# A change to a kernel

A Trainium2 kernel in raw Bass. Each change is traced through the code before it is run; then its result is given, and at the end why.

## The inputs

From the reference program:

~~~python
D_MODEL = 1024
BATCH = 1
SEQ = 512
DEPTH = 1
D_MIX = D_MODEL
CONV_CH = D_MIX // 2
CONV_WIDTH = 31
FOX_HEADS = 8
FOX_HEAD_DIM = 64
FOX_WIDTH = FOX_HEADS * FOX_HEAD_DIM
Q_BLOCK = 128
N_MEM = 256
MEM_HEADS = 4
MEM_HEAD_DIM = 128
MEM_INNER = MEM_HEADS * MEM_HEAD_DIM
D_FF = 4 * D_MODEL
EPS = 1e-6
NEG_INF = -1e30
IN_COLS = 2 * CONV_CH + 3 * FOX_WIDTH + FOX_HEADS
DEPTH_2 = 2
N_MIXERS = 2
N_MLA_LAYERS = (DEPTH_2 + 1) // N_MIXERS
N_HYENA_LAYERS = DEPTH_2 // N_MIXERS
MLA_HEADS = 8
QK_NOPE_DIM = 128
QK_ROPE_DIM = 64
V_HEAD_DIM = 128
Q_LORA_RANK = 384
KV_LORA_RANK = 256
MLA_IN_DIM = Q_LORA_RANK + KV_LORA_RANK + QK_ROPE_DIM
ROPE_THETA = 10000.0
HYENA_ORDER = 2
HYENA_EMB_DIM = 33
HYENA_FILTER_WIDTH = 64
HYENA_FAST_DECAY = 0.3
HYENA_SLOW_DECAY = 1.5
HYENA_TARGET = 1e-2
SHORT_CONV_WIDTH = 3
D_FF_2 = 2816
FFN_CONV_WIDTH = 3
NORM_EPS = 1e-5
RMS_EPS = 1e-6
DEEPNORM_ALPHA = (2.0 * DEPTH_2) ** 0.25
DEEPNORM_BETA = (8.0 * DEPTH_2) ** -0.25
def setup_inputs(seed=0):
    out = dict(first_inputs(seed))
    for name, value in second_inputs(seed + 1).items():
        if name != "x":
            out[name + "_2"] = value
    return out
def setup_inputs(seed=0):
    import zlib
    import numpy as np
    out = dict(_drawn_inputs(seed))
    spreads = {}
    factors = {'mla_g_q_2': 8.0,
     'mla_g_kv_2': 8.0,
     'hy_freq_2': 4.566,
     'hy_d_bias_2': 4.884,
     'ln1_b_2': 2.675}
    for name, (base, spread) in spreads.items():
        noise = np.random.default_rng([zlib.crc32(name.encode()), seed]).standard_normal(out[name].shape)
        drawn = base * np.exp(spread * noise) if base else spread * noise
        out[name] = __import__('jax').numpy.asarray(drawn.astype(out[name].dtype))
    for name, factor in factors.items():
        out[name] = (out[name] * factor).astype(out[name].dtype)
    return out
~~~

## The kernel

This version passes the check below. Parts that the changes do not touch are left out, as marked.

~~~python
from contextlib import ExitStack
import numpy as np
import concourse.bass as bass
from concourse import mybir
F = mybir.dt.float32
R = mybir.dt.float32r
I32 = mybir.dt.int32
ALU = mybir.AluOpType
ACT = mybir.ActivationFunctionType
AX = mybir.AxisListType.X
S = 512
D = 1024
ALPHA = float(np.float32((2.0 * 2) ** 0.25))
MAGIC = 12582912.0
TWO_PI = 6.283185307179586
# ... lines 16 to 21 stand in the diff
MLA_SCALE = float(192.0 ** -0.5)
ROOT_D = 1.0 / 32
# ... lines 24 to 31 left out
POFF, _at = {}, 0
for _n, _w in PCOLS:
    POFF[_n] = _at
# ... lines 35 to 43 stand in the diff
    *[("w_mq", i, 2048) for i in range(2)], *[("w_mo", i, 2048) for i in range(2)],
# ... lines 45 to 52 left out
for _o in range(2):
    CHUNKS += [("dft_z", 0, 2048), ("dft_i", 0, 2048)]
CHUNKS += [("hy_o", i, 2048) for i in range(4)]
CHUNKS += [("up2_1", i, 2048) for i in range(22)] + [("down2_1", i, 2048) for i in range(11)]
CH = {}
# ... lines 58 to 64 stand in the diff
        return self
QUIET = Quiet()
class Values:
# ... lines 68 to 71 left out
    def up(self, sem, *names, by=1):
        n = self.count[id(sem)] = self.count.get(id(sem), 0) + by
        for name in names:
            self.value[name] = (sem, n)
        return sem, by
    def now(self, sem):
        return sem, self.count.get(id(sem), 0)
    def at(self, *name):
        if not self.final:
            return None, 0
        return self.value[name]
class Lane:
    def __init__(self, eng):
        self.eng, self.passed = eng, {}
    def wait_ge(self, sem, value):
        if self.eng is None or self.passed.get(id(sem), 0) >= value:
            return
        self.eng.wait_ge(sem, value)
        self.passed[id(sem)] = value
# ... lines 91 to 96 left out
    def mm3(self, out, lh, ll, rh, rl, start, stop, shared=False):
        self.mm(out, ll, rh, start, False, shared)
        self.mm(out, lh, rl, False, False, shared)
        return self.mm(out, lh, rh, False, stop, shared)
    def turn(self, out, src, ident):
        return QUIET if self.eng is None else self.eng.transpose(out, src, ident)
    def act(self, out, src, fn, scale=1.0, bias=0.0, total=None):
        if self.eng is None:
            return QUIET
        if total is not None:
            return self.eng.activation(out, src, fn, bias=bias, scale=scale, accum_out=total)
        if fn == ACT.Copy:
            return self.eng.activation(out, src, fn, scale=scale)
        return self.eng.activation(out, src, fn, scale=scale, bias=bias)
    def copy(self, out, src, scale=1.0):
        return self.act(out, src, ACT.Copy, scale)
    def tt(self, out, a, b, op):
        return QUIET if self.eng is None else self.eng.tensor_tensor(out, a, b, op)
    def ts(self, out, a, s1, s2, o1, o2=None):
        if self.eng is None:
            return QUIET
        if s2 is None:
            return self.eng.tensor_scalar(out, a, s1, None, o1)
        return self.eng.tensor_scalar(out, a, s1, s2, o1, o2)
    def stt(self, out, a, s, b, o1, o2):
        if self.eng is None:
            return QUIET
        return self.eng.scalar_tensor_tensor(out=out, in0=a, scalar=s, in1=b, op0=o1, op1=o2)
    def low(self, out, src, high):
        return self.tt(out, src, high.bitcast(F), ALU.subtract)
# ... lines 127 to 132 left out
    def cast(self, out, src):
        return QUIET if self.eng is None else self.eng.tensor_copy(out, src)
    def dma(self, dst, src):
        return QUIET if self.eng is None else self.eng.dma_start(dst, src)
class Ring:
    def __init__(self, n):
        self.n, self.order, self.slot, self.before = n, [], {}, {}
# ... lines 140 to 142 left out
        self.before[name] = self.order[k - self.n] if k >= self.n else None
# ... lines 144 to 195 left out
def build(nc, t):
    es = ExitStack()
    BASE = 16512
    def sb(name, kb, shape, dt=F):
        return nc.alloc_sbuf_tensor_at(name, shape, dt, offset=BASE + int(kb * 1024))
    def sem(name):
        return es.enter_context(nc.semaphore(name))
    with es:
        psum = [es.enter_context(nc.psum_tensor(f"ps{i}", [128, 512], F)) for i in range(8)]
        acc, act_tile, dve_tile, pool_tile = sem("acc"), sem("act_tile"), sem("dve_tile"), sem("pool_tile")
        w_high, w_low, w_low2 = sem("w_high"), sem("w_low"), sem("w_low2")
        w_land = [sem(f"w_land{i}") for i in range(2)]
        kd_stored = [sem(f"kd_stored{i}") for i in range(16)]
# ... lines 209 to 215 stand in the diff
        V = Values()
        up, at, now = V.up, V.at, V.now
        ring = temporaries()
        bank_of, earlier = {}, {}
        X = sb("X", 0, [128, 8, 512])
# ... lines 221 to 223 left out
        PAR = sb("PAR", 72, [128, NPC])
        IDT = sb("IDT", 75, [128, 128])
        ONE = sb("ONE", 75.5, [128, 128])
        IDR = sb("IDR", 76, [128, 128], R)
        MKR = sb("MKR", 76.5, [128, 128], R)
        SM = sb("SM", 77, [128, 256])
        TMP = [sb(f"TMP{i}", 78 + 2 * i, [128, 512]) for i in range(6)]
        RS, DG = TMP[4], TMP[5]
        A = 90
        FW = sb("FW", A, [64, 4096])
        WPH = sb("WPH", A + 16, [64, 2048], R)
        WPL = sb("WPL", A + 24, [64, 2048], R)
        HPH = sb("HPH", A + 32, [128, 2, 4, 1024], R)
        HPL = sb("HPL", A + 64, [128, 2, 4, 1024], R)
# ... lines 238 to 244 stand in the diff
        QH = sb("QH", A + 32, [128, 4, 512], R)
# ... lines 246 to 325 left out
        def par(name, i=0, p=slice(0, 128)):
            c = POFF[name] + i
            return PAR[p, c:c + 1]
        def bank(*group):
            return psum[bank_of[group]]
        def tmp(*name):
            return TMP[ring.slot[name]]
        def blk(i):
            return slice(128 * i, 128 * i + 128)
# ... lines 335 to 341 stand in the diff
        def turned(j):
            return slice((0, 512, 896)[j], (512, 896, 1280)[j])
        def tensor_program(pe):
            turn, held, tenant, begun = [0], set(), [None] * 8, set()
            def open_bank(*group, hold=False):
# ... lines 347 to 366 left out
            def chunk(n):
                pe.wait_ge(*at("w_high", n))
                pe.wait_ge(*at("w_low", n))
                if n in SHARED:
                    pe.wait_ge(*at("w_low2", n))
                return WH[n % 2], WL[n % 2]
# ... lines 373 to 399 left out
            def gemm(group, chunks, KT, MT, operand, need, after=None, between=None, base=0, head=True):
                def step(ps, m, k, wh, wl):
                    col = (k * MT + m) * 128
                    pe.wait_ge(*at(*need(k)))
                    return pe.mm3(ps[:], wh[:, col:col + 128], wl[:, col:col + 128], *operand(k), k == 0, k == KT - 1)
                for c, n in enumerate(chunks):
                    wh, wl = chunk(n)
# ... lines 407 to 418 left out
                    else:
                        for m in range(MT):
                            g = base + c * MT + m
                            ps = open_bank(group, g)
                            for k in range(KT):
                                ins = step(ps, m, k, wh, wl)
                            ins.then_inc(*up(acc, (group, g), *[("w_used", n)] * (m == MT - 1)))
                            if after:
# ... lines 427 to 435 stand in the diff
                if l == 0:
                    pe.wait_ge(*at("zf"))
                    lhs, rhs = SM[0:33, 0:64], TMP[1][0:33, :]
                else:
                    pe.wait_ge(*at("sin", l - 1))
                    lhs, rhs = SM[0:64, 64 * l:64 * l + 64], TMP[0 if l == 1 else 3][0:64, :]
                pe.mm(ps[0:64, :], lhs, rhs, True, True).then_inc(*up(acc, ("mlp", l)))
            def make_h(sgn, o, c, rb):
                for q in (rb, 2 + rb):
                    ps = open_bank("h", sgn, o, q, c)
                    pe.wait_ge(*at("fh3"))
                    pe.wait_ge(*at("wp", sgn, o, c))
# ... lines 448 to 492 stand in the diff
                if n == 0:
                    ps = open_bank("ft_")
                    pe.wait_ge(*at("fs_"))
# ... lines 496 to 501 stand in the diff
            ps = open_bank("cum")
            pe.wait_ge(*at("lf"))
            pe.wait_ge(*at("tri"))
            for k in range(4):
                ins = pe.mm(ps[0:8, 128 * k:512], SM[:, 128 + 8 * k:136 + 8 * k], DG[:, 0:512 - 128 * k], k == 0, k == 3)
            ins.then_inc(*up(acc, ("cum",)))
            gemm("ag", CH["win_ag"][2:4], 8, 2, feat, lambda k: ("hn", 0, k), base=4, head=False)
            vb = [open_bank("v", b) for b in range(4)]
            for c, n in enumerate(CH["win_v"]):
                wh, wl = chunk(n)
# ... lines 512 to 520 left out
            def qk_tile(n):
                if n >= 8:
                    return
                wh, wl = chunk(CH["win_qk"][n // 2])
                ps = open_bank("qk", n)
                for k in range(8):
                    col = (2 * k + n % 2) * 128
# ... lines 528 to 810 left out
            for o in range(2):
                n = CH["dft_z"][o]
                wh, wl = chunk(n)
                for m in range(4):
                    for part in range(2):
                        odd = 2 * (part ^ (m // 2))
                        for c in range(2):
                            ps = open_bank("zf", o, m, part, c)
                            for kt in range(2):
                                col = kt * 1024 + 256 * m + 128 * part
# ... lines 821 to 827 left out
                wh, wl = chunk(n)
                def istep(m, k):
                    part, mf = k % 2, k // 2
                    h = part ^ (mf // 2)
                    col = 256 * (4 * part + mf)
# ... lines 833 to 852 left out
        def scalar_program(act):
            done = [0]
            def weights(n):
                while done[0] <= min(n, len(CHUNKS) - 1):
                    i = done[0]
                    done[0] += 1
                    cols, s = CHUNKS[i][2], i % 2
                    act.wait_ge(*at("w_land", i))
                    if i >= 2:
                        act.wait_ge(*at("w_used", i - 2))
                    act.copy(WH[s][:, 0:cols], W32[s][:, 0:cols]).then_inc(*up(w_high, ("w_high", i)))
            def out(*names):
# ... lines 865 to 885 stand in the diff
                    act.wait_ge(*at("ht", sgn, o, q, c))
                    if o == 1:
                        act.wait_ge(*at("sp", 0, "s" if sgn else "c", 3, c))
                        if sgn == 0:
                            act.wait_ge(*at("sp", 0, "x", 0, c))
                    high(HPH[:, sgn, q, half(c)], bank("h", sgn, o, q, c)[:], ("hp", sgn, o, q, c))
# ... lines 892 to 950 stand in the diff
                    *out(("root", *sums), ("free", *sums)))
            def roots_next():
# ... lines 953 to 962 stand in the diff
            act.wait_ge(*now(act_tile))
            act.act(e1, e1, ACT.Exp, -1.0).then_inc(*out())
            act.wait_ge(*now(act_tile))
            act.act(e1, e1, ACT.Ln, 1.0, par("one")).then_inc(*out(("ln",)))
            def gate(j):
# ... lines 968 to 976 stand in the diff
            act.wait_ge(*now(act_tile))
# ... lines 978 to 988 stand in the diff
                act.act(VH[:, b, :], bank("v", b)[:], ACT.Identity, SM[:, 4 + b:5 + b]).then_inc(*out(("vv", b, "hi")))
# ... lines 990 to 1043 left out
            for h in range(8):
# ... lines 1045 to 1055 left out
                if h == 7:
                    for j in range(4):
# ... lines 1058 to 1060 left out
                        act.wait_ge(*now(act_tile))
# ... lines 1062 to 1064 left out
                if h == 4:
                    act.wait_ge(*at("mem"))
                    act.act(MSQ[:], MX[:], ACT.Square, ROOT_D).then_inc(*out(("msq",)))
                if h == 5:
                    for j in range(4):
# ... lines 1070 to 1076 stand in the diff
                        act.wait_ge(*at("fo", 6))
                        high(HMH[k], tmp("mn", k)[:, 0:256], ("hm", k))
            mem_k_high(1)
            def y_out(s, name, Y, group, n, *need):
# ... lines 1081 to 1083 left out
                act.copy(Y[:, n, :], bank(group, n)[:]).then_inc(*out(("y", s, n)))
# ... lines 1085 to 1357 left out
        def vector_program(dve):
            taps = [0]
            def out(*names):
                return up(dve_tile, *names)
            def weights(n):
                cols, s = CHUNKS[n][2], n % 2
                h = cols // 2
                dve.wait_ge(*at("w_high", n))
                dve.low(WL[s][:, h:cols], W32[s][:, h:cols], WH[s][:, h:cols]).then_inc(*up(w_low2, ("w_low2", n)))
            def low(dst, src, hi, name, *names):
                dve.wait_ge(*at(*name, "hi"))
                dve.low(dst, src, hi).then_inc(*out(name, *names))
# ... lines 1370 to 1372 left out
            def inverse(sums, slot, names, nb=4):
# ... lines 1374 to 1382 stand in the diff
                dve.ts(kq, arg, 1.0 / TWO_PI, MAGIC, ALU.mult, ALU.add).then_inc(*out())
                dve.wait_ge(*now(dve_tile))
                dve.ts(kq, kq, MAGIC, None, ALU.subtract).then_inc(*out())
                for c in (C1, C2, C3):
                    dve.wait_ge(*now(dve_tile))
                    dve.stt(arg, kq, -c, arg, ALU.mult, ALU.add).then_inc(*out())
# ... lines 1389 to 1400 stand in the diff
                dve.wait_ge(*at("dec"))
                dve.tt(TMP[n % 2][:], bank("h", sgn, o, rb, c)[:], DEC[:, rb, half(c)], ALU.mult).then_inc(*out())
            def h_mirror(n):
                sgn, o, c, rb = UNITS[n]
                b = bank("h", sgn, o, 2 + rb, c)
                dve.wait_ge(*at("h", sgn, o, 2 + rb, c))
                dve.tt(b[:], b[:], DEC[:, 2 + rb, half(c)], ALU.mult).then_inc(*out(("hd", n)))
            def h_sum(n):
                sgn, o, c, rb = UNITS[n]
                dve.wait_ge(*at("hd", n))
                dve.tt(bank("h", sgn, o, rb, c)[:], TMP[n % 2][:], bank("h", sgn, o, 2 + rb, c)[:], ALU.add).then_inc(
                    *out(("ht", sgn, o, rb, c)))
            def h_difference(n):
                sgn, o, c, rb = UNITS[n]
                b = bank("h", sgn, o, 2 + rb, c)
                dve.tt(b[:], TMP[n % 2][:], b[:], ALU.subtract).then_inc(
                    *out(("ht", sgn, o, 2 + rb, c), *[("tf", "fa", n % 2)] * (n >= 14)))
            def h_low(n, d):
                sgn, o, c, rb = UNITS[n]
# ... lines 1420 to 1430 stand in the diff
            for n in range(17):
# ... lines 1432 to 1434 left out
                    h_decay(n)
                if n:
# ... lines 1437 to 1456 stand in the diff
            dve.tt(FZ[:], bank("f")[0:8, :], RS[0:8, :], ALU.mult).then_inc(*out(("fs_",), ("free", "f")))
            dve.wait_ge(*at("ft_"))
# ... lines 1459 to 1464 stand in the diff
            dve.wait_ge(*at("ln"))
            dve.tt(SM[:, 128:160], SM[:, 96:128], SM[:, 64:96], ALU.subtract).then_inc(*out(("lf",)))
# ... lines 1467 to 1838 left out
            for o in range(2):
                for m in range(4):
                    for c in range(2):
# ... lines 1842 to 1858 left out
                        dve.tt(q[3], pi[:], kr2, ALU.mult).then_inc(
                            *out(("yi", o, m, c), ("free", "zf", o, m, 1, c), *[("kbu", o, m)] * c))
# ... lines 1861 to 1863 left out
                    y_low(o, k)
# ... lines 1865 to 1870 stand in the diff
                        dve.wait_ge(*at("z2", 0, m))
                    dve.stt(v1, v1, db, ps[:, 0:256], ALU.mult, ALU.add).then_inc(*out())
                    dve.stt(v2, v2, db, ps[:, 0:256], ALU.mult, ALU.add).then_inc(*out())
                    dve.wait_ge(*now(dve_tile))
                    dve.tt(v1, v1, ps[:, 256:512], ALU.add).then_inc(*out())
                    dve.tt(v2, v2, ps[:, 256:512], ALU.subtract).then_inc(*out(("zv", o, m), ("free", "zi", o, m)))
                    if m % 2 == 0:
                        dve.wait_ge(*now(dve_tile))
# ... lines 1879 to 1888 left out
            hy_low(7)
# ... lines 1890 to 1896 stand in the diff
        def pool_program(pool):
            done = [0]
            def weights(n):
                while done[0] <= min(n, len(CHUNKS) - 1):
# ... lines 1901 to 1909 left out
            def out(*names):
                return up(pool_tile, *names)
            def wp(sgn, o, c):
                c0 = 2048 * o + 512 * c
# ... lines 1914 to 1921 stand in the diff
                q = 1024 * sgn + 512 * c
                pool.wait_ge(*at("wp", sgn, o, c, "hi"))
                pool.low(WPL[:, q:q + 512], filter_sum(sgn, o, c), WPH[:, q:q + 512]).then_inc(
                    *out(("wp", sgn, o, c), *[("tf", "fw", c)] * (sgn and o)))
            wp(0, 0, 0)
# ... lines 1927 to 1949 stand in the diff
                        pool.wait_ge(*at(*name, k - 1))
                    pool.wait_ge(*at(*need, 0))
                    pool.wait_ge(*at(*need, k))
# ... lines 1953 to 1974 stand in the diff
                if q > 1:
                    pool.wait_ge(*at("msum", q))
            for j in range(1, 4):
                pool.wait_ge(*at("tap", j, 30))
                if j > 1:
# ... lines 1980 to 1986 stand in the diff
            def squares(s, name, start, end):
                add_up(DG[:], lambda n: tmp(name, n)[:], min(end, 6), ("ysq", s), ("yacc", s), (name,), start)
            def post(s, Y):
                for k in range(2, 8):
                    pool.wait_ge(*at("yn", s, k))
                    pool.tt(X[:, k, :], X[:, k, :], Y[:, k, :], ALU.add).then_inc(*out(("xr", s, k)))
# ... lines 1993 to 2077 left out
        def sync_program(sp):
            def load(name, dst, src):
                sp.dma(dst, src).then_inc(*up(land[name], (name,), by=16))
            def weights(*chunks):
                for n in chunks:
                    name, i, cols = CHUNKS[n]
                    if n >= 2:
                        sp.wait_ge(*at("w_high", n - 2))
                        sp.wait_ge(*at("w_low", n - 2))
                        if n - 2 in SHARED:
                            sp.wait_ge(*at("w_low2", n - 2))
                    sp.dma(W32[n % 2][:, 0:cols], t[name][i]).then_inc(*up(w_land[n % 2], ("w_land", n), by=16))
            turn = [0]
            def store_kd(o, row, nm):
# ... lines 2092 to 2125 stand in the diff
            sp.wait_ge(*at("nlo"))
            sp.wait_ge(*at("qa"))
            sp.wait_ge(*at("ka"))
            for q, (dst, src, row) in enumerate([(QA, CHI, 0), (QA, CLO, 1), (KA, NHI, 2), (KA, NLO, 3)]):
# ... lines 2130 to 2146 stand in the diff
                if o:
                    sp.wait_ge(*at("kbu", 0, 0))
# ... lines 2149 to 2155 stand in the diff
                    elif o:
                        sp.wait_ge(*at("kbu", 0, m + 2))
                    else:
                        sp.wait_ge(*at("xs"))
                    for k in range(36):
                        sp.wait_ge(*at("kd", k))
# ... lines 2162 to 2172 stand in the diff
            for k in range(8):
# ... lines 2174 to 2194 left out
def layout(v):
    f32 = np.float32
    o = {}
    def cut(w, kt, mt):
        K, M = w.shape
        n = M // (128 * mt)
        return np.ascontiguousarray(w.reshape(kt, 128, n, mt * 128).transpose(2, 1, 0, 3).reshape(n, 128, -1))
# ... lines 2202 to 2237 left out
        up = v["ffn_w_up_2"][l]
# ... lines 2239 to 2243 left out
    fq = np.concatenate([np.arange(0, 512, 2), np.arange(1, 512, 2)])
    ph = (np.outer(fold, fq) % 1024) * (2 * np.pi / 1024)
    cr, si = np.cos(ph), -np.sin(ph)
    cr[0, 256:512] = 0.0
    si[0, 0:256] = 0.0
# ... lines 2249 to 2256 stand in the diff
    si[:, 0] = alt[0:256]
    o["dft_z"] = cut(pairs(cr, si).astype(f32), 2, 8)
# ... lines 2259 to 2264 left out
    zf = np.concatenate([ln, np.cos(fr * w), -np.sin(fr * w)], 1)[times]
    o["zfeat"] = np.ascontiguousarray(zf.T.astype(f32))
    dl = np.abs(np.linspace(np.log(0.3) / 1e-2, np.log(1.5) / 1e-2, 1024, dtype=f32))
    dec = np.exp(-ln * dl)[times]
    dec[0] = 0.0
# ... lines 2270 to 2278 left out
    def feat(x):
        return np.ascontiguousarray(x.T.reshape(8, 128, -1).transpose(1, 0, 2))
# ... lines 2281 to 2303 left out
    p[:, POFF["inv"]] = np.tile(inv, 4)
# ... lines 2305 to 2311 left out
def kernel(**inputs):
# ... lines 2313 to 2317 left out
    for name, a in arrays.items():
# ... lines 2319 to 2324 stand in the diff
    got = np.asarray(r.results[0]["out_0"])
    return np.ascontiguousarray(got.transpose(1, 0, 2).reshape(1024, 512).T)[None]
~~~

## The check

Each version is built for the chip and then run in the instruction-level simulator with its race detector on. The run must end, and the outputs must be finite and agree with the reference within bounds. A version can fail by a data race, a semaphore race, a deadlock, NaN or inf, wrong values, a read of memory that it has not written, or a refusal by the build. The simulator fills memory that was never written with NaN and refuses most reads of bytes that still belong to an earlier tile.

## Change 1, to the kernel above

~~~diff
--- before.py
+++ after.py
@@ -16,6 +16,7 @@
 C1 = 6.28125
 C2 = 0.0019350051879882812
 C3 = TWO_PI - C1 - C2
+TURN = 6.283185
 PI_IN = 3.1415925
 HALF_PI = 1.5707963267948966
 MEM_SCALE = float(128.0 ** -0.5)
@@ -35,9 +36,7 @@
     _at += _w
 NPC = _at
 CHUNKS = [
-    ("dft_c", 0, 1024), ("dft_kx", 0, 256), ("dft_s", 0, 1024),
-    ("dft_c", 0, 1024), ("dft_kx", 0, 256), ("dft_s", 0, 1024),
-    ("win_f", 0, 64), *[("win_ag", i, 2048) for i in range(4)], *[("win_v", i, 2048) for i in range(2)],
+    ("dft_cs", 0, 2048), ("dft_kx", 0, 256), *[("win_ag", i, 2048) for i in range(4)], *[("win_v", i, 2048) for i in range(2)],
     *[("win_qk", i, 2048) for i in range(4)], *[("w_mk", i, 2048) for i in range(2)],
     *[("w_out", i, 2048) for i in range(4)],
     *[("w_mv", i, 2048) for i in range(2)],
@@ -58,7 +57,7 @@
 for _i, (_n, _k, _w) in enumerate(CHUNKS):
     CH.setdefault(_n, []).append(_i)
 PIECES = {CH[_n][-1] + 2 for _n in ("w_out", "w_mo", "w_down", "mla_o", "down2_0", "hy_o")}
-SHARED = {n for n in range(7, len(CHUNKS)) if CHUNKS[n - 1][2] < 1000 or CHUNKS[n][:2] == ("hy_o", 1)}
+SHARED = {n for n in range(1, len(CHUNKS)) if CHUNKS[n - 1][2] < 1000 or CHUNKS[n][:2] == ("hy_o", 1)}
 UNITS = [(sgn, o, c, rb) for o in range(2) for sgn in range(2) for c in range(2) for rb in range(2)]
 class Quiet:
     def then_inc(self, sem, n):
@@ -209,7 +208,8 @@
         kb_land = [sem("kb_land0"), sem("kb_land1")]
         kx_land = sem("kx_land")
         land = {}
-        for name in ("par", "idt", "mk", "zf", "f1", "fw", "dec", "tri", "mem", "pos", "xs", "xl",
+        for name in ("par", "idt", "mk", "zf", "f1", "fw", "dec", "wf", "e0", "e000", "e001", "e010", "e011",
+                     "tri", "mem", "pos", "xs", "xl",
                      *[f"x{k}" for k in range(8)], *[f"aug{q}{g}" for q in range(4) for g in range(2)],
                      *[f"out{k}" for k in range(8)]):
             land[name] = sem("c_" + name)
@@ -238,7 +238,12 @@
         DEC = sb("DEC", A + 96, [128, 4, 1024])
         H3H = sb("H3H", A + 112, [64, 512], R)
         H3L = sb("H3L", A + 114, [64, 512], R)
-        STG = [X[:, k, :] for k in range(8)] + [sb(f"STG{k}", A + 96 + 2 * k, [128, 512])[:] for k in range(8)]
+        STG = [sb(f"STG{k}", 32 + 2 * k if k < 4 else A + 88 + 2 * k, [128, 512])[:] for k in range(12)]
+        F32 = sb("F32", A + 116, [128, 64])
+        FH = sb("FH", A + 116.25, [128, 64], R)
+        FL = sb("FL", A + 116.5, [128, 64], R)
+        E0 = [TMP[4][0:1, :], TMP[5][0:1, :]]
+        EB = sb("EB", 34, [16, 128])
         KD, XD = t["kd"], t["xd"]
         HH = sb("HH", A, [128, 8, 512], R)
         HL = sb("HL", A + 16, [128, 8, 512], R)
@@ -335,7 +340,9 @@
         def half(c):
             return slice(512 * c, 512 * c + 512)
         def filter_sum(sgn, o, c):
-            return TMP[2 + c][0:64, :] if o else X[0:64, (0, 1, 6, 7)[2 * sgn + c], :]
+            return TMP[2 + c][0:64, :] if o or sgn else STG[c][0:64, :]
+        def staged(k):
+            return STG[k % 4 if k < 28 else k - 24]
         def logits(h, i):
             c = 128 if i == 1 else 0
             return bank("fs", h, max(i, 1))[:, c:c + 128 * (i + 1)]
@@ -427,9 +434,6 @@
                                 after(g)
             def feat(k):
                 return HH[:, k, :], HL[:, k, :]
-            pe.wait_ge(*at("ones"))
-            pe.wait_ge(*at("idt"))
-            pe.wait_ge(*at("mkr"))
             for l in range(3):
                 ps = open_bank("mlp", l)
                 pe.wait_ge(*at("f1"))
@@ -448,45 +452,39 @@
                     w = 1024 * sgn + 512 * c
                     pe.mm3(ps[:], H3H[:, blk(q)], H3L[:, blk(q)], WPH[:, w:w + 512], WPL[:, w:w + 512],
                            True, True).then_inc(*up(acc, ("h", sgn, o, q, c)))
-            def make_first(o):
-                ps = open_bank("e0", o)
-                for m in range(8):
-                    pe.wait_ge(*at("wp", 0, o, m // 4))
-                    ins = pe.mm3(ps[:, 2 * m:2 * m + 2], WPH[:, blk(m)], WPL[:, blk(m)], H3H[:, 0:2], H3L[:, 0:2],
-                                 True, True)
-                ins.then_inc(*up(acc, ("e0", o)))
             def spectrum(n, o, kind, part, nm, between=None):
                 wh, wl = chunk(n)
                 for c in range(2):
                     for m in range(nm):
                         ps = open_bank("sp", o, kind, m, c)
                         for kt in range(2):
-                            col = kt * 128 * nm + 128 * m
+                            col = kt * 128 * nm + 128 * m + 1024 * part
                             q = 2 * (part ^ (m // 2)) + kt
                             pe.wait_ge(*at("hp", part, o, q, c))
                             ins = pe.mm3(ps[:], wh[:, col:col + 128], wl[:, col:col + 128], HPH[:, part, q, half(c)],
                                          HPL[:, part, q, half(c)], kt == 0, kt == 1)
-                        last = [("w_used", n)] * (m == nm - 1 and c == 1)
+                        last = [("w_used", n)] * (m == nm - 1 and c == 1 and o == 1 and kind != "c")
                         ins.then_inc(*up(acc, ("sp", o, kind, m, c), *last))
                         if between and m < 2:
                             between(c, m)
             for c in range(2):
                 for rb in range(2):
                     make_h(0, 0, c, rb)
-            make_first(0)
             spectrum(0, 0, "c", 0, 4, lambda c, rb: make_h(1, 0, c, rb))
             spectrum(1, 0, "x", 0, 1)
-            spectrum(2, 0, "s", 1, 4, lambda c, rb: make_h(0, 1, c, rb))
-            make_first(1)
-            spectrum(3, 1, "c", 0, 4, lambda c, rb: make_h(1, 1, c, rb))
-            spectrum(4, 1, "x", 0, 1)
-            spectrum(5, 1, "s", 1, 4)
-            wh, wl = chunk(6)
+            spectrum(0, 0, "s", 1, 4, lambda c, rb: make_h(0, 1, c, rb))
+            spectrum(0, 1, "c", 0, 4, lambda c, rb: make_h(1, 1, c, rb))
+            spectrum(1, 1, "x", 0, 1)
+            spectrum(0, 1, "s", 1, 4)
+            pe.wait_ge(*at("ones"))
+            pe.wait_ge(*at("idt"))
+            pe.wait_ge(*at("mkr"))
+            pe.wait_ge(*at("wf_"))
             ps = open_bank("f")
             for k in range(8):
                 pe.wait_ge(*at("hn", 0, k))
-                ins = pe.mm3(ps[0:8, :], wh[:, 8 * k:8 * k + 8], wl[:, 8 * k:8 * k + 8], *feat(k), k == 0, k == 7)
-            ins.then_inc(*up(acc, ("f",), ("w_used", 6)))
+                ins = pe.mm3(ps[0:8, :], FH[:, 8 * k:8 * k + 8], FL[:, 8 * k:8 * k + 8], *feat(k), k == 0, k == 7)
+            ins.then_inc(*up(acc, ("f",)))
             column_sum([(("xcol",), DG, ("xacc", 7), None, ("xcol",))])
             spread("rs", 0, slot=4)
             def turn_f(n):
@@ -496,6 +494,10 @@
                     for b in range(4):
                         ins = pe.turn(ps[:, 8 * b:8 * b + 8], FZ[:, blk(b)], IDT[0:8, 0:8])
                     ins.then_inc(*up(acc, ("ft_",)))
+                if n == 1:
+                    ps = open_bank("eb")
+                    pe.wait_ge(*at("e0"))
+                    pe.turn(ps[:, 0:16], EB[:], IDT[0:16, 0:16]).then_inc(*up(acc, ("eb",)))
             reserve("co", 0)
             reserve("co", 1)
             gemm("ag", CH["win_ag"][0:2], 8, 2, feat, lambda k: ("hn", 0, k), turn_f)
@@ -865,21 +867,17 @@
                 return up(act_tile, *names)
             def high(dst, src, name, scale=1.0):
                 act.copy(dst, src, scale).then_inc(*out((*name, "hi")))
-            act.wait_ge(*at("idt"))
-            act.copy(IDR[:], IDT[:])
-            act.wait_ge(*at("mk"))
-            act.copy(MKR[:], TMP[0][:, 0:128]).then_inc(*out(("mkr",)))
-            act.wait_ge(*at("par"))
+            act.wait_ge(*at("ones"))
+            act.act(SM[64:128, 255:256], ONE[64:128, 0:1], ACT.Sin)
             def sine(l):
                 a = TMP[3 if l == 1 else 0][0:64, :]
                 act.wait_ge(*at("arg", l))
-                act.act(a, a, ACT.Sin).then_inc(*out(("sin", l)))
+                act.act(a, a, ACT.Sin, -TURN).then_inc(*out(("sin", l)))
             def wp_high(sgn, o, c):
                 q = 1024 * sgn + 512 * c
                 act.wait_ge(*at("wpt", sgn, o, c))
                 if o == 1:
                     act.wait_ge(*at("h", sgn, 0, 3, 1))
-                    act.wait_ge(*at("e0", 0))
                 high(WPH[:, q:q + 512], filter_sum(sgn, o, c), ("wp", sgn, o, c))
             def h_high(sgn, o, c, rb):
                 for q in (rb, 2 + rb):
@@ -892,59 +890,66 @@
             sine(0)
             wp_high(0, 0, 0)
             sine(1)
-            weights(0)
             wp_high(0, 0, 1)
             sine(2)
             act.wait_ge(*at("sin", 2))
             high(H3H[:], TMP[0][0:64, :], ("fh3",))
             wp_high(1, 0, 0)
             wp_high(1, 0, 1)
-            for c in range(2):
-                for rb in range(2):
-                    h_high(0, 0, c, rb)
+            h_high(0, 0, 0, 0)
+            weights(0)
+            h_high(0, 0, 0, 1)
+            act.wait_ge(*at("idt"))
+            act.copy(IDR[:], IDT[:])
+            act.wait_ge(*at("mk"))
+            act.copy(MKR[:], TMP[5][:, 0:128]).then_inc(*out(("mkr",)))
+            h_high(0, 0, 1, 0)
+            weights(1)
+            act.wait_ge(*at("wf"))
+            high(FH[:], F32[:], ("wfh",))
+            h_high(0, 0, 1, 1)
             turn = [0]
             def stage(o, kind, m, c):
                 k = turn[0]
-                s = k % 8 + (8 if k >= 28 else 0)
                 turn[0] += 1
                 act.wait_ge(*at("sp", o, kind, m, c))
-                if 8 <= k < 28:
-                    act.wait_ge(*at("kd", k - 8))
+                if 4 <= k < 28:
+                    act.wait_ge(*at("kd", k - 4))
                 if k == 28:
                     act.wait_ge(*at("ht", 1, 1, 3, 1))
-                act.copy(STG[s], bank("sp", o, kind, m, c)[:]).then_inc(
+                act.copy(staged(k), bank("sp", o, kind, m, c)[:]).then_inc(
                     *out(("stage", k), ("free", "sp", o, kind, m, c)))
             def x_high(k):
+                act.wait_ge(*at("par"))
                 act.wait_ge(*at("x", k))
-                act.wait_ge(*at("sp", 1, "x", 0, 1))
+                act.wait_ge(*at("h", 1, 1, 3, 1))
                 act.act(HH[:, k, :], X[:, k, :], ACT.Identity, par("g_mix_pre", k)).then_inc(*out(("hn", 0, k, "hi")))
                 if ring.before["xs", k] is not None:
                     act.wait_ge(*at("tf", *ring.before["xs", k]))
                 act.act(tmp("xs", k)[:], X[:, k, :], ACT.Square, ROOT_D).then_inc(*out(("xsq", k)))
             for o in range(2):
-                weights(3 * o + 1)
-                if o == 1:
-                    wp_high(1, 1, 0)
-                    wp_high(1, 1, 1)
                 for c in range(2):
                     for m in range(4):
                         stage(o, "c", m, c)
-                        if m % 2:
+                        if m in (0, 2):
                             h_high(1, o, c, m // 2)
-                weights(3 * o + 2)
-                stage(o, "x", 0, 0)
-                stage(o, "x", 0, 1)
-                weights(3 * o + 3)
-                if o == 0:
-                    wp_high(0, 1, 0)
-                    wp_high(0, 1, 1)
+                        if m == 1 and o == 0 and c == 1:
+                            wp_high(0, 1, 0)
+                            wp_high(0, 1, 1)
+                for c in range(2):
+                    stage(o, "x", 0, c)
+                    if o == 1:
+                        x_high(c)
                 for c in range(2):
                     for m in range(4):
                         stage(o, "s", m, c)
-                        if o == 1:
-                            x_high(4 * c + m)
-                        elif m % 2:
+                        if o == 1 and 4 * c + m < 6:
+                            x_high(4 * c + m + 2)
+                        if o == 0 and m in (0, 2):
                             h_high(0, 1, c, m // 2)
+                        if m == 1 and o == 0 and c == 1:
+                            wp_high(1, 1, 0)
+                            wp_high(1, 1, 1)
             def root(sums, slot, eps, nb=4):
                 act.wait_ge(*at(*sums))
                 act.act(SM[:, slot:slot + nb], bank(*sums)[:, 0:nb], ACT.Sqrt, 1.0, par(eps)).then_inc(
@@ -953,10 +958,13 @@
                 act.act(SM[:, 255:256], par("one"), ACT.Sqrt)
             def scale_out(name):
                 act.wait_ge(*at("rs", name))
+                if name == 0:
+                    act.wait_ge(*at("e010"))
                 act.copy(RS[:], bank("rs", name)[:]).then_inc(*out(("rscale", name), ("free", "rs", name)))
+            roots_next()
+            weights(2)
             root(("xcol",), 0, "eps6")
             scale_out(0)
-            weights(7)
             z, e1 = SM[:, 32:64], SM[:, 64:96]
             act.wait_ge(*at("fz"))
             act.act(e1, z, ACT.Abs).then_inc(*out())
@@ -968,9 +976,9 @@
                 act.wait_ge(*at("gz", j))
                 g = tmp("sg", j)[:]
                 act.act(g, g, ACT.Sigmoid).then_inc(*out(("sig", j)))
-            weights(8)
+            weights(3)
             gate(0)
-            weights(9)
+            weights(4)
             gate(1)
             act.wait_ge(*at("cum"))
             high(CHI[:], bank("cum")[0:8, :], ("cum_",))
@@ -978,11 +986,11 @@
             act.copy(NHI[:], CHI[:].bitcast(F), -1.0).then_inc(*out(("nhi",)))
             act.wait_ge(*at("cum_"))
             act.copy(NLO[:], CLO[:].bitcast(F), -1.0).then_inc(*out(("nlo",)))
-            weights(10)
+            weights(5)
             gate(2)
-            weights(11)
+            weights(6)
             gate(3)
-            weights(13)
+            weights(8)
             for b in range(4):
                 act.wait_ge(*at("v", b))
                 act.wait_ge(*at("inv", "xs"))
@@ -1070,7 +1078,7 @@
                         act.wait_ge(*at("xc", j))
                         act.act(CO2[:, j, :], CO[:, j, :], ACT.Square, 512.0 ** -0.5).then_inc(*out(("csq", j)))
                     root(("ms",), 24, "eps6", 2)
-                    weights(18)
+                    weights(13)
                 if h == 6:
                     for k in range(8):
                         act.wait_ge(*at("mnt", k))
@@ -1374,9 +1382,8 @@
                 dve.wait_ge(*at("root", *sums))
                 dve.recip(SM[:, slot + 4:slot + 4 + nb], SM[:, slot:slot + nb]).then_inc(*out(*names))
             dve.fill(ONE[:], 1.0).then_inc(*out(("ones",)))
-            dve.wait_ge(*at("par"))
-            dve.wait_ge(*at("idt"))
-            dve.wait_ge(*at("mkr"))
+            dve.wait_ge(*at("f1"))
+            dve.ts(SM[0:64, 196:197], SM[0:64, 195:196], 1.0 / TWO_PI, None, ALU.mult).then_inc(*out())
             def reduce_angle(arg, P, *names):
                 kq = TMP[4][0:P, :]
                 dve.wait_ge(*now(dve_tile))
@@ -1389,12 +1396,25 @@
                 dve.wait_ge(*now(dve_tile))
                 dve.ts(arg, arg, PI_IN, -PI_IN, ALU.min, ALU.max).then_inc(*out(*names))
             def layer(l):
-                arg = TMP[3 if l == 1 else 0][0:64, :]
-                dve.wait_ge(*at("f1"))
+                arg, kq = TMP[3 if l == 1 else 0][0:64, :], TMP[4][0:64, :]
+                dve.wait_ge(*now(dve_tile))
                 dve.wait_ge(*at("mlp", l))
-                dve.ts(arg, bank("mlp", l)[0:64, :], SM[0:64, 192 + l:193 + l], SM[0:64, 195:196], ALU.add,
+                dve.ts(arg, bank("mlp", l)[0:64, :], SM[0:64, 192 + l:193 + l], SM[0:64, 196:197], ALU.add,
                        ALU.mult).then_inc(*out(("free", "mlp", l)))
-                reduce_angle(arg, 64, ("arg", l))
+                dve.wait_ge(*now(dve_tile))
+                dve.ts(kq, arg, MAGIC, None, ALU.add).then_inc(*out())
+                dve.wait_ge(*now(dve_tile))
+                dve.stt(arg, kq, MAGIC, arg, ALU.subtract, ALU.subtract).then_inc(*out(("arg", l)))
+            def keep_first(n):
+                sgn, o, c, rb = UNITS[n]
+                if sgn or rb:
+                    return
+                if c:
+                    dve.wait_ge(*at("mkr"))
+                if o:
+                    dve.wait_ge(*at(f"e00{c}"))
+                dve.wait_ge(*at("h", 0, o, 0, c))
+                dve.cast(E0[c], bank("h", 0, o, 0, c)[0:1, :]).then_inc(*out(("first", o, c)))
             def h_decay(n):
                 sgn, o, c, rb = UNITS[n]
                 dve.wait_ge(*at("h", sgn, o, rb, c))
@@ -1420,11 +1440,6 @@
                 q = 2 * d + rb
                 low(HPL[:, sgn, q, half(c)], bank("h", sgn, o, q, c)[:], HPH[:, sgn, q, half(c)],
                     ("hp", sgn, o, q, c), ("free", "h", sgn, o, q, c))
-            def d_bias(o):
-                w = POFF["d_bias"] + 8 * o
-                dve.wait_ge(*at("e0", o))
-                dve.tt(SM[:, 232 + 8 * o:240 + 8 * o], bank("e0", o)[:, 0:16:2], PAR[:, w:w + 8], ALU.add).then_inc(
-                    *out(("db", o), ("free", "e0", o)))
             for l in range(3):
                 layer(l)
             low(H3L[:], TMP[0][0:64, :], H3H[:], ("fh3",))
@@ -1437,20 +1452,20 @@
                     h_low(n - 1, 1)
                 if n < 16:
                     h_mirror(n)
+                    keep_first(n)
                     h_sum(n)
                     h_difference(n)
-                if n in (5, 13):
-                    d_bias(n // 8)
+            dve.wait_ge(*at("par"))
             for k in range(8):
                 dve.wait_ge(*at("hn", 0, k, "hi"))
                 dve.stt(HL[:, k, :], X[:, k, :], par("g_mix_pre", k), HH[:, k, :].bitcast(F), ALU.mult,
                         ALU.subtract).then_inc(*out(("hn", 0, k)))
+            weights(2)
             inverse(("xcol",), 0, [("inv", "xs"), ("col", "rs", 0)])
-            for k in range(28, 36):
+            for k in range(24, 36):
                 dve.wait_ge(*at("kd", k))
             dve.wait_ge(*at("sp", 1, "s", 3, 1))
             dve.fill(U[:, :, 0:30], 0.0).then_inc(*out(("u0",)))
-            weights(7)
             bf = PAR[:, POFF["b_forget"]:POFF["b_forget"] + 8]
             dve.wait_ge(*at("f"))
             dve.wait_ge(*at("rscale", 0))
@@ -1459,6 +1474,10 @@
             for b in range(4):
                 ins = dve.tt(SM[:, 32 + 8 * b:40 + 8 * b], bank("ft_")[:, 8 * b:8 * b + 8], bf, ALU.add)
             ins.then_inc(*out(("fz",), ("free", "ft_")))
+            db = POFF["d_bias"]
+            dve.wait_ge(*at("eb"))
+            dve.tt(SM[:, 232:248], bank("eb")[:, 0:16], PAR[:, db:db + 16], ALU.add).then_inc(
+                *out(("bias",), ("free", "eb")))
             dve.wait_ge(*at("fz"))
             dve.ts(SM[:, 96:128], SM[:, 32:64], 0.0, None, ALU.min).then_inc(*out())
             dve.wait_ge(*now(dve_tile))
@@ -1865,6 +1884,7 @@
                 for m in range(8):
                     ps, db = bank("zi", o, m), SM[:, 232 + 8 * o + m:233 + 8 * o + m]
                     v1, v2 = VG[0][:, m, 0:256], VG[0][:, m, 256:512]
+                    dve.wait_ge(*at("bias"))
                     dve.wait_ge(*at("zi", o, m))
                     dve.wait_ge(*at("zs", o, m))
                     if o:
@@ -1890,7 +1910,7 @@
             dve.wait_ge(*at("xl"))
             for n in range(8):
                 if n == 1:
-                    weights(127)
+                    weights(CH["hy_o"][1])
                 deep(2, "ho", n)
             deep_norm(2)
             ffn(1)
@@ -1914,8 +1934,9 @@
                 pool.wait_ge(*at("fw"))
                 if o:
                     pool.wait_ge(*at("fh3"))
-                if o and sgn:
-                    pool.wait_ge(*at("wp", 0, 1, c))
+                    pool.wait_ge(*at("wp", 1 - sgn, sgn, c))
+                if (sgn, o, c) == (1, 0, 1):
+                    pool.wait_ge(*at("mlp", 2))
                 pool.tt(filter_sum(sgn, o, c), FW[:, c0:c0 + 512], FW[:, c0 + 1024:c0 + 1536],
                         ALU.subtract if sgn else ALU.add).then_inc(*out(("wpt", sgn, o, c)))
             def wp_low(sgn, o, c):
@@ -1927,23 +1948,20 @@
             wp(0, 0, 1)
             wp_low(0, 0, 0)
             wp(1, 0, 0)
+            wp_low(0, 0, 1)
             wp(1, 0, 1)
-            wp_low(0, 0, 1)
-            weights(0)
             wp_low(1, 0, 0)
             wp_low(1, 0, 1)
-            weights(2)
-            wp(0, 1, 0)
-            wp(0, 1, 1)
-            wp_low(0, 1, 0)
-            wp_low(0, 1, 1)
-            weights(3)
-            wp(1, 1, 0)
-            wp(1, 1, 1)
-            weights(4)
-            wp_low(1, 1, 0)
-            wp_low(1, 1, 1)
-            weights(6)
+            weights(0)
+            weights(1)
+            pool.wait_ge(*at("wfh", "hi"))
+            pool.low(FL[:], F32[:], FH[:]).then_inc(*out(("wf_",)))
+            for sgn in range(2):
+                for c in range(2):
+                    wp(sgn, 1, c)
+                for c in range(2):
+                    wp_low(sgn, 1, c)
+            pool.wait_ge(*at("e011"))
             def add_up(dst, tile, n, need, name, freed=None, start=1):
                 for k in range(start, n + 1):
                     if k > 1:
@@ -1953,22 +1971,23 @@
                     names = [("tf", *freed, i) for i in ((0, 1) if k == 1 else (k,))] if freed else []
                     pool.tt(dst, tile(0) if k == 1 else dst, tile(k), ALU.add).then_inc(*out((*name, k), *names))
             add_up(DG[:], lambda k: tmp("xs", k)[:], 7, ("xsq",), ("xacc",), ("xs",))
-            weights(8)
+            weights(3)
             def gate(j):
                 pool.wait_ge(*at("sig", j))
                 pool.tt(tmp("sg", j)[:], tmp("sg", j)[:], RS[:], ALU.mult).then_inc(*out(("sgm", j)))
             gate(0)
-            weights(9)
+            weights(4)
             gate(1)
             for k in range(28, 36):
                 pool.wait_ge(*at("kd", k))
+            pool.wait_ge(*at("f"))
             pool.fill(QA[:].bitcast(F), 1.0).then_inc(*out(("qa",)))
             pool.fill(KA[:].bitcast(F), 1.0).then_inc(*out(("ka",)))
-            weights(10)
+            weights(5)
             gate(2)
-            weights(11)
+            weights(6)
             gate(3)
-            weights(17)
+            weights(12)
             pool.wait_ge(*at("msq"))
             for q in (4, 2, 1):
                 pool.tt(MSQ[:, 0:q, :], MSQ[:, 0:q, :], MSQ[:, q:2 * q, :], ALU.add).then_inc(*out(("msum", q)))
@@ -1980,7 +1999,7 @@
                     pool.wait_ge(*at("cacc", j - 1))
                 pool.tt(DG[:], CO[:, 0, :] if j == 1 else DG[:], CO[:, j, :], ALU.add).then_inc(*out(("cacc", j)))
             add_up(CO2[:, 0, :], lambda j: CO2[:, j, :], 3, ("csq",), ("c2acc",))
-            weights(18)
+            weights(13)
             for k in range(8):
                 pool.wait_ge(*at("hm", k, "hi"))
                 pool.low(HML[:, k, :], tmp("mn", k)[:, 0:256], HMH[k]).then_inc(*out(("hm", k), ("tf", "mn", k)))
@@ -2092,34 +2111,43 @@
                 for c in range(2):
                     for m in range(nm):
                         k = turn[0]
-                        s = k % 8 + (8 if k >= 28 else 0)
                         turn[0] += 1
                         sp.wait_ge(*at("stage", k))
-                        sp.dma(KD[o, row + 2 * m, :, half(c)], STG[s]).then_inc(*up(kd_stored[s], ("kd", k), by=16))
+                        sp.dma(KD[o, row + 2 * m, :, half(c)], staged(k)).then_inc(
+                            *up(kd_stored[k % 4 if k < 28 else k - 24], ("kd", k), by=16))
+            def store_first(o):
+                for c in range(2):
+                    sp.wait_ge(*at("first", o, c))
+                    load(f"e0{o}{c}", t["ed"][o:o + 1, half(c)], E0[c])
+            load("f1", SM[0:64, :], t["fsmall"])
+            load("zf", TMP[1][0:33, :], t["zfeat"])
+            load("fw", FW[:], t["fw_out"])
+            load("dec", DEC[:], t["decay"])
+            weights(0)
+            load("idt", IDT[:], t["consts"][:, 0:128])
+            load("mk", TMP[5][:, 0:128], t["consts"][:, 128:256])
             load("par", PAR[:], t["par"])
-            load("idt", IDT[:], t["consts"][:, 0:128])
-            load("mk", TMP[0][:, 0:128], t["consts"][:, 128:256])
-            load("zf", TMP[1][0:33, :], t["zfeat"])
-            load("f1", SM[0:64, :], t["fsmall"])
-            load("fw", FW[:], t["fw_out"])
-            weights(0)
-            load("dec", DEC[:], t["decay"])
-            weights(1, 2, 3)
+            load("wf", F32[:], t["win_f"][0])
+            weights(1)
+            for k in range(8):
+                sp.dma(X[:, k, :], t["xt"][:, k, :]).then_inc(*up(land[f"x{k}"], ("x", k), by=16))
+            store_first(0)
+            weights(2)
             store_kd(0, 0, 4)
-            weights(4)
+            weights(3)
             store_kd(0, 8, 1)
-            weights(5)
             store_kd(0, 1, 4)
-            weights(6)
+            store_first(1)
             store_kd(1, 0, 4)
-            weights(7)
             store_kd(1, 8, 1)
-            weights(8)
-            for k in range(8):
-                sp.wait_ge(*at("kd", 20 + (k - 20) % 8))
-                sp.dma(X[:, k, :], t["xt"][:, k, :]).then_inc(*up(land[f"x{k}"], ("x", k), by=16))
             store_kd(1, 1, 4)
-            weights(9, 10, 11)
+            weights(4, 5, 6)
+            for o in range(2):
+                for c in range(2):
+                    sp.wait_ge(*at(f"e0{o}{c}"))
+            for k in range(24, 28):
+                sp.wait_ge(*at("kd", k))
+            load("e0", EB[:], t["ed"].rearrange("o (m p) -> (o m) p", p=128))
             sp.wait_ge(*at("rs", 0))
             load("tri", DG[:], t["consts"][:, 256:768])
             sp.wait_ge(*at("nhi"))
@@ -2130,17 +2158,17 @@
                 for g in range(2):
                     sp.dma(dst[row:row + 97:32, g, :].bitcast(F), src[4 * g:4 * g + 4, :].bitcast(F)).then_inc(
                         *up(land[f"aug{q}{g}"], ("aug", q, g), by=16))
-            weights(*range(12, 20))
+            weights(*range(7, 15))
             sp.wait_ge(*at("qk", 7))
             load("mem", MX[:], t["memt"])
-            weights(*range(20, 65))
+            weights(*range(15, 60))
             sp.wait_ge(*at("rps", 3))
             load("pos", POSI[:], t["pos"])
-            weights(*range(65, 114))
+            weights(*range(60, 109))
             for k in range(8):
                 sp.wait_ge(*at("x1", 1, k))
             load("xs", XD, X[:])
-            weights(*range(114, 125))
+            weights(*range(109, 120))
             for o in range(2):
                 for i in (22, 23):
                     sp.wait_ge(*at("hyu", i))
@@ -2149,7 +2177,7 @@
                 for k in (8, 9, 26, 27)[2 * o:2 * o + 2]:
                     sp.wait_ge(*at("kd", k))
                 sp.dma(KX[:], KD[o, 8]).then_inc(*up(kx_land, ("kx", o), by=16))
-                weights(125 + 2 * o)
+                weights(120 + 2 * o)
                 for m in range(4):
                     if m >= 2:
                         sp.wait_ge(*at("kbu", o, m - 2))
@@ -2162,11 +2190,11 @@
                     sp.dma(KB[m % 2][:].rearrange("p (a c) -> p a c", a=2),
                            KD[o, 2 * m:2 * m + 2].rearrange("a p c -> p a c")).then_inc(
                         *up(kb_land[m % 2], ("kb", o, m), by=16))
-                weights(126 + 2 * o)
+                weights(121 + 2 * o)
             sp.wait_ge(*at("kbu", 1, 2))
             sp.wait_ge(*at("kbu", 1, 3))
             load("xl", X[:], XD)
-            weights(*range(129, len(CHUNKS)))
+            weights(*range(124, len(CHUNKS)))
             for k in range(8):
                 sp.wait_ge(*at("x1", 3, k))
                 load(f"out{k}", t["out"][:, k, :], X[:, k, :])
@@ -2249,8 +2277,7 @@
     alt = (-1.0) ** tt_
     crx = cr[:, 0:128].copy()
     crx[:, 0] = alt[fold]
-    o["dft_c"] = cut(cr.astype(f32), 2, 4)
-    o["dft_s"] = cut(si.astype(f32), 2, 4)
+    o["dft_cs"] = np.concatenate([cut(cr.astype(f32), 2, 4), cut(si.astype(f32), 2, 4)], 2)
     o["dft_kx"] = cut(crx.astype(f32), 2, 1)
     ph = (np.outer(2 * tt_[0:256] + 1, fq) % 2048) * (2 * np.pi / 2048)
     cr, si = np.cos(ph), -np.sin(ph)
@@ -2319,6 +2346,7 @@
         t[name] = nc.dram_tensor(f"in_{name}", a.shape, mybir.dt.from_np(a.dtype), kind="ExternalInput").ap()
     t["out"] = nc.dram_tensor("out_0", (128, 8, 512), F, kind="ExternalOutput").ap()
     t["kd"] = nc.dram_tensor("kd", (2, 9, 128, 1024), F, kind="Internal").ap()
+    t["ed"] = nc.dram_tensor("ed", (2, 1024), F, kind="Internal").ap()
     t["xd"] = nc.dram_tensor("xd", (128, 8, 512), F, kind="Internal").ap()
     build(nc, t)
     r = _run(nc, [{f"in_{n}": a for n, a in arrays.items()}], core_ids=[0])
~~~

### Trace

1. The hunks in order.
- Constants: TURN is added. CHUNKS merges dft_c and dft_s into chunk 0 (2048 columns), with dft_kx as chunk 1. win_f leaves the list, so win_ag starts at 2 and later indices drop by 5. SHARED starts at 1.
- `land` gains wf, e0 and e000 to e011. STG moves from X to 32..40 KB plus A+96..A+112. F32, FH, FL (A+116), E0 (row 0 of TMP4/TMP5) and EB (34 KB) are new.
- filter_sum moves to STG and TMP2/3.
- PE: make_first is gone, chunk 0 is reused four times, f uses FH/FL, and an "eb" transpose is added in turn_f.
- ACT: new Sin scale, reordered stages, renumbered weights.
- DVE: shorter range reduction, keep_first, one bias add from eb.
- Pool: reordered wp, FL, waits on e011 and f.
- SP: new load order, store_first, EB load.
- Host: dft_cs and DRAM ed.

2. Sine. arg = (mlp+b)·freq/2π in turns. kq = arg+MAGIC, then `(kq - MAGIC) - arg` is minus the fraction, and `ACT.Sin, -TURN` restores the sign. The largest angle is 0.5·6.283185 = 3.1415925, below π. SM column 196 is written before layer 0's `dve.wait_ge(*now(dve_tile))`, so its read follows its write.

3. Does the warm-up write to SM[64:128, 255] meet the f1 load? That load covers SM[0:64]; the partitions are disjoint.

4. filter_sum reuse. (0,0,c) uses STG[c]; stage 0 writes STG[0] only after sp, which follows hp, h and wp(0,0,0). PE issues all four make_h(0,0,...) before the first spectrum, so STG[1] is finished with as well. (1,0,1) writes TMP3, which mlp 2 reads, and `pool.wait_ge(*at("mlp", 2))` orders that. (0,1,c) waits wp(1,0,c), and (1,1,c) waits wp(0,1,c).

5. Staging slots. For k=4, slot 0 waits kd 0; k=27 is slot 3 and waits kd 23; k=28..35 use slots 4..11 once each. Those lie on DEC, and k=28 waits ht(1,1,3,1), the last unit's difference. Each kd_stored semaphore has one DMA in flight, so its full increment of 16 is unambiguous.

6. Do h units 4 to 8 stall on PSUM? Assuming plain rotation (open_bank is left out), unit 8's q=0 takes a bank freed by a stage, and its q=2 one freed by h_low(7, 0), which DVE runs before h_decay(8). h_decay(8) needs q=0 only, so no cycle appears.

7. keep_first. n=0 copies bank row 0 to TMP4, n=2 waits mkr before TMP5, and n=8 and 10 wait e000 and e001. h_sum then overwrites the bank just read. The Trainium skill says that the next Vector instruction does not start until the pipeline is empty, so that write follows the read. Row 0 of the undecayed product is the old make_first column 0. Pool's DG write waits e011, and scale_out(0)'s RS write waits e010.

8. Space. FL ends at 16512 + 206.75·1024 = 228224 bytes, under 224 KiB = 229376. HH is written after h(1,1,3,1), when FW and WPH have been read for the last time.

9. Weights 0 to 3. Chunk 0's w_used is sp(1,"s",3,1), and chunk 1's is sp(1,"x",0,1). Chunk 2 is SHARED because chunk 1 has 256 columns, and DVE has `weights(2)`. ACT runs `weights(2)` before `root(("xcol",)...)`, and DVE runs its own before inverse, so nothing is circular there.

10. The new EB load. Who must move before it? SP issues `weights(4, 5, 6)` and only afterwards `load("e0", EB[:], ...)`. In SP's weights, `sp.wait_ge(*at("w_high", n - 2))` and the matching w_low wait guard the W32 slot.
- n=4 needs w_high 2, w_low 2 and w_low2 2, all reached without eb.
- n=5 needs w_high 3 and w_low 3. ACT runs `weights(3)` after its Ln, which needs only fz, and Pool's `weights(3)` precedes its gate(0).
- n=6 needs w_high 4 and w_low 4.

11. When does w_high 4 come? ACT's order is `weights(3)`, `gate(0)`, `weights(4)`, `gate(1)`. gate(0) starts with `act.wait_ge(*at("gz", j))` at j=0. So the EB load sits behind gz 0.

12. Who makes gz 0? Its line is left out. Its value is the pre-sigmoid gate in tmp("sg",0), from the "ag" matmul in PSUM. The Trainium skill says that GpSimd and DMA cannot reach PSUM and that TensorE cannot read it. ACT's code up to gate is printed and waits for gz without making it. That leaves DVE.

13. Where on DVE? From the h loop's end to lf the order is printed: hn lows, inverse, u0, FZ, fz, then the new `dve.wait_ge(*at("eb"))`, then ln and lf. None of these writes tmp("sg",0), so gz 0 lies after the eb wait. The Vector queue is in order, so a blocked wait holds everything behind it.

14. Where does eb come from? turn_f at n=1: `pe.wait_ge(*at("e0"))`, then the transpose raising ("eb",). e0 is the SP load of step 10. The cycle is: DVE waits eb, PE waits e0, SP waits w_high 4 inside weights(6), ACT waits gz 0, and DVE must pass eb to give gz 0.

15. Could an earlier wait open it? The kd 24..27 and e0xx waits are met, but they also stand after weights(6). Pool's `weights(4)` waits behind sig 0 from ACT in any case. The old order had the tri load after the same three chunks, but there DVE had no such wait before gz 0. The old d_bias took its value inside the h loop, straight from PSUM.

16. Remaining places. The ed read waits all four stores. EB is [16,128], giving columns 8·o+m, which match SM 232..247 and PAR's d_bias. The chunk numbers on SP (120, 121, 124) agree with the shift of 5.

17. Weighing. The values, buffers and space hold as far as printed. The one fault found is the five-link wait cycle through e0, and it needs no special timing: on every schedule SP stops at weights(6), and the other engines stop behind it. The forecast is a deadlock, with only gz's unprinted producer line as a reservation.

Verdict before the run: it deadlocks (chance of passing: 6 in 100).

### Result

The version failed with a data race.

~~~text
RaceCondition: Single-core race (core 0)
WRITE(ps3) without proper synchronization with prior op READ(ps3) which is DVE instruction #15, but this WRITE is only synchronized with DVE instructions through #14.
Prior Instruction I-3853 : DVE TensorCopy out=[dt.float32@TMP4_66_set:[[512, 1], [1, 512]]] in=[dt.float32@ps3_set:[[512, 1], [1, 512]]]  update:S[dve_tile]++1
Current Instruction I-3855 : DVE TensorTensor wait:S[dve_tile]>=14 out=[dt.float32@ps3_set:[[512, 128], [1, 512]]] in=[dt.float32@TMP0_62_set:[[512, 128], [1, 512]], dt.float32@ps4_set:[[512, 128], [1, 512]]] op=AluOpType.add  update:S[dve_tile]++1
Prior Instruction Traceback:
  File
~~~

## Trying a fix

The write to ps3 is unit 0's `h_sum`; the prior read is `keep_first`'s cast into TMP4. Counting dve_tile: ones 1, column 196 2, three layers 11, H3L 12, `h_decay` 13, `h_mirror` 14, cast 15. `h_sum` waits only for hd 0, which is 14, so placing `keep_first(n)` after `h_mirror(n)` leaves the cast uncounted. Step 7 wrongly relied on the pipeline. Casting first makes the cast 14 and hd 15, so the existing wait covers both; the same call mends units 2, 8 and 10. The traceback is cut. The cycle of steps 10 to 14 remains behind this race: eb needs a load queued after chunk 6, which needs gate 0, whose gz producer is likely on DVE behind eb. Loading EB before chunks 4 to 6 breaks it.

~~~diff
--- before.py
+++ after.py
@@ -1452,6 +1452,6 @@
                     h_low(n - 1, 1)
                 if n < 16:
+                    keep_first(n)
                     h_mirror(n)
-                    keep_first(n)
                     h_sum(n)
                     h_difference(n)
@@ -2142,5 +2142,4 @@
             store_kd(1, 8, 1)
             store_kd(1, 1, 4)
-            weights(4, 5, 6)
             for o in range(2):
                 for c in range(2):
@@ -2149,4 +2148,5 @@
                 sp.wait_ge(*at("kd", k))
             load("e0", EB[:], t["ed"].rearrange("o (m p) -> (o m) p", p=128))
+            weights(4, 5, 6)
             sp.wait_ge(*at("rs", 0))
             load("tri", DG[:], t["consts"][:, 256:768])
~~~

Each `h_sum` now waits past the cast that reads its bank. EB's load waits only for stores already issued, so e0 and eb no longer depend on gate 0. No tensor or semaphore is added. The kd 24 to 27 waits still clear EB's staging slot. The main risk is a left-out tensor near 34 KB, or another race in the large reordering that the first stop hid. A pass is more likely than not. Chance of passing: 66 in 100.

The patched version passed the check.

The run bears out the first hunk: the reported race is gone and the version passed in the simulator, though the patched version was not run on a chip. The patch cures the race. The SP hunk was not tested alone, so the deadlock it removes is unproven. Given up: units 2, 8 and 10 hold `h_mirror` behind the waits in `keep_first`, and chunks 4 to 6 load only after the EB waits.

## Why change 1 failed

The message shows that queue order on the Vector engine was not enough for this pair: a read of row 0 of the bank, then a write of all its 128 partitions, with no wait that counts the read. The run does not report every such pair: `h_difference` writes the bank that `h_sum` has just read, over the same elements, which it also reads itself, and with no wait between them, in both versions that passed; that does not show that queue order is enough there. Before the change, the unit's only DVE read of that bank ahead of `h_sum` was `h_decay`, whose count lies below `hd`.

On a chip the result is unclear. The Trainium skill's VectorE page describes a drain, yet says that an instruction that is not held starts earlier, and measures only stale reads after writes, not a write after a read.

The trace in hindsight. Step 7 went wrong. It claimed "the next Vector instruction does not start until the pipeline is empty, so that write follows the read". It took the drain for a fence and passed over that page's own warning, that the drain is not a data-visibility fence and that an instruction not held starts earlier. It did not compare the cast's count with the value of `hd`. Step 17's statement that the buffers hold falls with it.

The deadlock of steps 10 to 15 was not run: the race stopped the simulator earlier. It is likely real, with the producer line of `gz` not printed. The patched version issues `load("e0", EB[:], ...)` before `weights(4, 5, 6)`, so SP no longer waits for `w_high` 4 before that load, and it does not have the cycle.

To carry over. When an instruction is added between a semaphore's producer and its waiter on the same engine, and it reads what the waiter writes, check that the waited value, or another wait before the write, counts the new instruction; queue order on VectorE alone did not satisfy the race detector here.
